# A change to a kernel

A Trainium2 kernel in raw Bass. Each change is traced through the code before it is run; then its result is given, and at the end why.

## The inputs

From the reference program:

~~~python
D_MODEL = 1024
BATCH = 1
SEQ = 512
DEPTH = 2
N_MEM = 256
EPS = 1e-6
POOL_WINDOWS = (2, 4, 8, 16)
POOL_MAX_W = max(POOL_WINDOWS)
POOL_GROUPS = len(POOL_WINDOWS)
POOL_WIDTH = D_MODEL // 2
POOL_GROUP_DIM = POOL_WIDTH // POOL_GROUPS
SGU_WIDTH = D_MODEL // 2
SGU_GROUPS = 4
SGU_GROUP_DIM = SGU_WIDTH // SGU_GROUPS
SGU_CHUNK = 128
EVEN_IN = POOL_WIDTH + 2 * SGU_WIDTH
DIL_HEADS = 8
DIL_HEAD_DIM = 64
DIL_WIDTH = DIL_HEADS * DIL_HEAD_DIM
DIL_PAIRS = ((128, 1), (512, 4), (2048, 16))
DIL_BLOCK = 128
ROPE_THETA = 500000.0
ROPE_DIM = DIL_HEAD_DIM // 4
RET_HEADS = 4
RET_HEAD_DIM = 128
RET_WIDTH = RET_HEADS * RET_HEAD_DIM
RET_CHUNK = 128
RET_THETA = 10000.0
ODD_SIZES = (DIL_WIDTH, DIL_WIDTH, DIL_WIDTH, RET_WIDTH, RET_WIDTH, RET_WIDTH, RET_WIDTH)
ODD_IN = sum(ODD_SIZES)
XATTN_HEADS = 4
XATTN_HEAD_DIM = D_MODEL // XATTN_HEADS
D_FF = -(-8 * D_MODEL // (3 * 256)) * 256
N_EVEN = (DEPTH + 1) // 2
N_ODD = DEPTH // 2
_drawn_inputs = setup_inputs
def setup_inputs(seed: int = 0) -> dict:
    key = jax.random.key(seed)
    ks = iter(jax.random.split(key, 32))
    f32 = jnp.float32
    def normal(shape, fan_in):
        return jax.random.normal(next(ks), shape, f32) * (fan_in ** -0.5)
    def gain(shape):
        return 1.0 + 0.02 * jax.random.normal(next(ks), shape, f32)
    return {
        "x": jax.random.normal(next(ks), (BATCH, SEQ, D_MODEL), f32),
        "mem": jax.random.normal(next(ks), (BATCH, N_MEM, D_MODEL), f32),
        "even_mix_norm": gain((N_EVEN, D_MODEL)),
        "even_w_in": normal((N_EVEN, D_MODEL, EVEN_IN), D_MODEL),
        "pool_w": normal((N_EVEN, POOL_GROUPS, POOL_GROUP_DIM, POOL_GROUP_DIM), POOL_GROUP_DIM),
        "pool_scale": gain((N_EVEN, POOL_WIDTH)),
        "sgu_norm": gain((N_EVEN, SGU_WIDTH)),
        "sgu_w": normal((N_EVEN, SGU_GROUPS, SGU_CHUNK, SGU_CHUNK), SGU_CHUNK),
        "sgu_b": gain((N_EVEN, SGU_GROUPS, SGU_CHUNK)),
        "even_w_out": normal((N_EVEN, POOL_WIDTH + SGU_WIDTH, D_MODEL), POOL_WIDTH + SGU_WIDTH),
        "odd_mix_norm": gain((N_ODD, D_MODEL)),
        "odd_w_in": normal((N_ODD, D_MODEL, ODD_IN), D_MODEL),
        "odd_w_out": normal((N_ODD, DIL_WIDTH + RET_WIDTH, D_MODEL), DIL_WIDTH + RET_WIDTH),
        "xattn_norm": gain((DEPTH, D_MODEL)),
        "mem_norm": gain((DEPTH, D_MODEL)),
        "xattn_wq": normal((DEPTH, D_MODEL, D_MODEL), D_MODEL),
        "xattn_wkv": normal((DEPTH, D_MODEL, 2 * D_MODEL), D_MODEL),
        "xattn_wo": normal((DEPTH, D_MODEL, D_MODEL), D_MODEL),
        "ffn_norm": gain((DEPTH, D_MODEL)),
        "ffn_w_gate_up": normal((DEPTH, D_MODEL, 2 * D_FF), D_MODEL),
        "ffn_w_down": normal((DEPTH, D_FF, D_MODEL), D_FF),
        "final_norm": gain((D_MODEL,)),
    }
def setup_inputs(seed=0):
    import zlib
    import numpy as np
    out = dict(_drawn_inputs(seed))
    spreads = {}
    factors = {'even_mix_norm': 3.057,
     'pool_scale': 4.463,
     'sgu_norm': 8.0,
     'sgu_b': 6.559,
     'odd_mix_norm': 4.555,
     'xattn_norm': 8.0,
     'mem_norm': 8.0,
     'ffn_norm': 3.24,
     'final_norm': 2.754}
    for name, (base, spread) in spreads.items():
        noise = np.random.default_rng([zlib.crc32(name.encode()), seed]).standard_normal(out[name].shape)
        drawn = base * np.exp(spread * noise) if base else spread * noise
        out[name] = __import__('jax').numpy.asarray(drawn.astype(out[name].dtype))
    for name, factor in factors.items():
        out[name] = (out[name] * factor).astype(out[name].dtype)
    return out
~~~

## The kernel

This version passes the check below. Parts that the changes do not touch are left out, as marked.

~~~python
from contextlib import ExitStack
import numpy as np
import concourse.bass as bass
from concourse import mybir
F32 = mybir.dt.float32
F32R = mybir.dt.float32r
ACT = mybir.ActivationFunctionType
ALU = mybir.AluOpType
AX = mybir.AxisListType
P = 128
D = 1024
S = 512
M = 256
KT = D // P
# ... lines 15 to 19 left out
LAYERS = 2
RING = 4
# ... lines 22 to 31 left out
PLAIN = 4
# ... lines 33 to 40 left out
FOLDS = KT // 2
# ... lines 42 to 45 left out
FOLD_SUM = {6: 1, 5: 0, 3: 2}
PLAIN_K = 16
# ... lines 48 to 62 left out
STEP_B = {1: 0, 7: 1, 6: 2, 2: 3, 4: 4, 5: 5, 3: 6}
# ... lines 64 to 76 left out
TURNED = 5
X_ORDER = (("xs", 0), ("xs", 1), ("xt", 0), ("xs", 2), ("xt", 1), ("xs", 3), ("xt", 2), ("xt", 3))
def aux_plan():
    who, at = [], {}
    def add(name, s):
        at[name] = len(who)
# ... lines 83 to 85 left out
    for layer in range(LAYERS):
# ... lines 87 to 118 left out
def program(nc, d):
    who, aux_at = aux_plan()
    with ExitStack() as ctx:
        def sem(name):
            return ctx.enter_context(nc.semaphore(name))
        def fixed(name, shape, dt=F32):
            return ctx.enter_context(nc.sbuf_tensor(name, shape, dt))
        base = (nc.sbuf_base + 31) // 32 * 32
        fixed("arena", [P, 136 * 256])
        def at(name, kib, shape, dt=F32):
            return nc.alloc_sbuf_tensor_at(name, shape, dt, offset=int(base + kib * 1024))
# ... lines 130 to 139 stand in the diff
        un = at("un", 12, [P, KT, S])
        uf_hi = at("uf_hi", 32, [P, KT, S], F32R)
        uf_lo = at("uf_lo", 48, [P, KT, S], F32R)
        s_f = [at(f"s_f{e}", 68 - 12 * e, [P, 3, S]) for e in range(2)]
# ... lines 144 to 195 left out
        hT = fixed("hT", [P, KT, S])
# ... lines 197 to 200 left out
        tmp = fixed("tmp", [P, 4, S])
        copy_1, copy_u, copy_7 = tmp[:, 2, 0:S // 2], tmp[:, 2, S // 2:S], tmp[:, 3, 0:S // 2]
# ... lines 203 to 209 left out
        sqsum = fixed("sqsum", [P, S])
        rstd_row = fixed("rstd_row", [P, S])
# ... lines 212 to 261 left out
        sq_ready = sem("sq_ready")
        sq_added = sem("sq_added")
# ... lines 264 to 304 left out
        fb_ready = sem("fb_ready")
        fbhi_ready = sem("fbhi_ready")
        fblo_ready = sem("fblo_ready")
        pre_in = sem("pre_in")
        third_in = sem("third_in")
# ... lines 310 to 315 stand in the diff
        fcopied = sem("fcopied")
        fquarter_ready = sem("fquarter_ready")
        fold_added = sem("fold_added")
        act_ready = sem("act_ready")
# ... lines 320 to 324 left out
        dve_step = sem("dve_step")
# ... lines 326 to 342 left out
        def slot_free(eng, n, i=None):
            ends, count = used[n]
            eng.wait_ge(fold_done if ends == "fold" else product_done if ends is None else acc_done if ends else unit_used,
# ... lines 346 to 418 left out
        def half(e):
            return slice(e * (S // 2), (e + 1) * (S // 2))
        def act_hi_tiles(k, n=1):
            return act_hi[:, k - PLAIN_K:k - PLAIN_K + n, :]
        def order_of(layer, i):
            return LAST_ORDER if (layer, i) == (LAYERS - 1, FOLDS - 1) else FOLD_ORDER
        def fold_at(layer, i, m):
            return 7 * (FOLDS * layer + i) + order_of(layer, i).index(m) + 1
        def fold_copy_at(layer, i, m):
            return 3 * (FOLDS * layer + i) + {1: 1, 7: 2, 6: 3}[m]
        def fold_quarter_at(layer, i, c):
            order = (11, 21, 22) if (layer, i) == (LAYERS - 1, FOLDS - 1) else (11, 22, 21)
            return 3 * (FOLDS * layer + i) + order.index(c) + 1
        def folded(layer, i):
            return 3 * (FOLDS * layer + i + 1)
        short = {F_UNIT[layer] + F_DN + j for layer in range(LAYERS) for j in range(KT)}
        def unit_cols(n):
            return slice(0, DFF - 2 * UW if n in short else UW)
        def plain_unit(layer, j):
            return F_UNIT[layer] + F_DN + j
        def fold_unit(layer, i, m=1):
            return F_UNIT[layer] + F_FOLD + 4 * i + FOLD_UNIT[m]
        def fold_number(layer, i):
            return FOLDS * layer + i
# ... lines 443 to 446 left out
        def mid_at(layer, i):
            return (FOLDS - 1) * layer + i
        def fold_bank(layer, i, m):
            e = {2: 2, 4: 1, 7: 1}.get(m, 0)
# ... lines 451 to 458 stand in the diff
            if m in (7, 5, 6):
                return fb_f[:, (7, 5, 6).index(m), :, :]
            k, c = fold_half(m)
# ... lines 462 to 475 stand in the diff
                for e in range(per):
                    mid[0] += e < per - 1
                    used.append((e == per - 1, t + j + 1 if e == per - 1 else mid[0]))
        def cols_used(t, tiles):
# ... lines 480 to 492 left out
        for layer in range(LAYERS):
# ... lines 494 to 522 left out
        def _(sp):
# ... lines 524 to 544 left out
            parts = [(out_f0[:, 0:4, :], 1, 0), (out_f0[:, 4:8, :], 2, 4), (out_f1[:, 0:2, :], 3, 8), (out_f1[:, 2:3, :], 4, 10)]
# ... lines 546 to 556 left out
        def _(act):
            def split(n, i=None):
# ... lines 559 to 565 left out
                act.activation(w_hi[:, s, c], raw[:, s, c], ACT.Copy).then_inc(hi_ready, 1)
            def residual(norm, j, gcol, t):
                act.wait_ge(acc_drained, t + 1)
                dst = sqsum[:, :] if j == 0 else tmp[:, j % 2, :]
                if j >= 3:
                    act.wait_ge(sq_added, (KT - 1) * (norm - 1) + j - 2)
                act.activation(dst, hT[:, j, :], ACT.Square).then_inc(sq_ready, 1)
                if gcol is not None:
                    dst = uf_hi if norm in (2, 5) else u_hi
# ... lines 575 to 583 left out
            def kv_hi_parts(layer, n):
                for o in kv_split_due(layer, n):
                    j = kv_tile_of(layer, o)
                    act.wait_ge(acc_drained, KV_ACC[layer] + o + 1)
                    act.activation(kv_tile(j, xk_hi, xv_hi), kv_tile(j, xk, xv), ACT.Copy).then_inc(kvhi_ready, 1)
            def y_hi_part(j, src, scale=1.0):
                act.activation(y_hi[:, j, :], src, ACT.Copy, scale=scale).then_inc(part_hi, 1)
# ... lines 591 to 594 left out
            def half_split(j, e):
                c = slice(e * (UW // 2), (e + 1) * (UW // 2))
                act.wait_ge(raw_in[j] if e else first_in[j], 16)
                act.activation(w_hi[:, j, c], raw[:, j, c], ACT.Copy).then_inc(hi_ready if e else first_hi, 1)
# ... lines 599 to 612 left out
            for j in range(KT):
# ... lines 614 to 627 left out
                if j >= 4:
                    q = j - 4
                    act.dma_start(hT[:, 2 * q:2 * q + 2, :], d["x_t"][:, 2 * q:2 * q + 2, :]).then_inc(x_in[q], 16)
# ... lines 631 to 680 left out
            def cross_attention(layer):
# ... lines 682 to 690 left out
                def turned(h):
                    for k in range(MT):
                        t = aux_at["xt", layer, h] + k
                        act.wait_ge(aux_done, t + 1)
                        act.activation(xpt_hi[:, h % 2, k, :], auxs[t % 4][:, :], ACT.Copy).then_inc(pthi_ready, 1)
                def parts(h):
# ... lines 697 to 700 left out
                def q_hi_part(j):
                    act.wait_ge(acc_drained, a0 + A_Q + j + 1)
                    act.activation(y_hi[:, j, :], xq[:, j, :], ACT.Copy).then_inc(qhi_ready, 1)
# ... lines 704 to 723 left out
            def ffn(layer):
# ... lines 725 to 733 left out
                def b_hi_part(m):
# ... lines 735 to 738 left out
                    act.activation(b_hi[:, STEP_B[m], :, :], b_raw(m), ACT.Copy).then_inc(bhi_ready, 1)
                def pair_hi(q):
# ... lines 741 to 748 left out
                    act.activation(pair_cols(w_hi, layer, q), pair_cols(raw, layer, q), ACT.Copy).then_inc(hi_ready, 2)
                def sum_hi(q):
# ... lines 751 to 754 left out
                    act.activation(s_hi[q % 2][:, b, :], s_f[q % 2][:, b, :], ACT.Copy).then_inc(shi_ready, 1)
                def copy_product(q, m):
# ... lines 757 to 759 left out
                    act.activation(pair_copy(q, m), bank_a(q)[:, :] if merged(q, m) else region_e(q) if m == 7 else region_a(q),
                                   ACT.Copy).then_inc(copied, 1)
                def low_copy(q):
# ... lines 763 to 765 left out
                    act.activation(pair_low, bank_a(q)[:, half(1)], ACT.Copy).then_inc(low_copied, 1)
                def gate_first(q):
                    act.wait_ge(quarter_ready, quarter_at(layer, q, 11))
                    act.activation(tmp[:, 0, half(0)], tmp[:, 0, half(0)], ACT.Silu).then_inc(gate_ready, 1)
# ... lines 770 to 772 left out
                def gate_second(q):
                    if q >= FIRST:
                        act.wait_ge(twelve_ready, low_at(layer, q))
                        src = tmp[:, 0, half(1)]
                    else:
                        act.wait_ge(product_done, product_at(layer, q, 3))
                        src = region_a(q)
                    act.activation(tmp[:, 0, half(1)], src, ACT.Silu).then_inc(gate_ready, 1)
                def act_hi_part(c):
# ... lines 782 to 785 left out
                    act.activation(act_hi_tiles(2 * c, 2), act_f[:, 2 * c:2 * c + 2, :], ACT.Copy).then_inc(ahi_ready, 1)
                def fold_b_hi(m):
# ... lines 788 to 792 left out
                    act.activation(fold_high(m), fold_raw(m), ACT.Copy).then_inc(fbhi_ready, 1)
                def fold_hi_part(i, m):
# ... lines 795 to 799 left out
                    act.activation(w_hi[:, n % RING, :], raw[:, n % RING, :], ACT.Copy).then_inc(hi_ready, 1)
                def fold_sum_hi(i, m):
                    if i:
                        act.wait_ge(fold_done, fold_at(layer, i - 1, m))
# ... lines 804 to 807 left out
                    elif m == 5 and i == 0:
                        act.wait_ge(pre_in, 32 * (layer + 1))
                    else:
                        act.wait_ge(lo_ready, fold_unit(layer, i, 4 if m == 3 else 7) + 1)
                    src = {6: t_mid, 5: t_pre, 3: t_last[:, :]}[m]
                    act.activation(t_hi[:, FOLD_SUM[m], :], src, ACT.Copy).then_inc(fshi_ready, 1)
# ... lines 814 to 829 stand in the diff
                        act.wait_ge(fold_done, fold_at(layer, FOLDS - 1, 5))
                    act.activation(u_hi[:, j, :], hT[:, j, :], ACT.Copy, scale=vecs[:, C_ODD + j:C_ODD + j + 1])\
                        .then_inc(uhi_ready, 1)
                for f in range(PLAIN):
# ... lines 834 to 856 left out
                for q in range(PAIRS):
# ... lines 858 to 860 left out
                    elif q % 2:
# ... lines 862 to 903 left out
                for i in range(FOLDS):
# ... lines 905 to 911 left out
                    elif layer == 0:
# ... lines 913 to 922 left out
                    elif layer == 0:
# ... lines 924 to 929 left out
                    elif layer == 0:
# ... lines 931 to 936 left out
                if layer == LAYERS - 1:
                    last_square(KT - 2, 0, 1)
                    last_square(KT - 1, 0, 2)
                    last_square(KT - 1, 1, 3)
                    last_square(KT - 2, 1, 5)
# ... lines 942 to 948 stand in the diff
                act.wait_ge(aux_free_v, freed_v(aux_at["out"] + TURNED - 1))
                act.wait_ge(rstd_ready, ROUND[6] + 2)
                for t in range(2):
                    act.activation(out_tok[:, t, :], out_tok[:, t, :], ACT.Copy, scale=rstd_tok[:, 2 + t:3 + t])\
# ... lines 953 to 955 left out
            def odd_mixer():
# ... lines 957 to 964 left out
                def partners(r, t, far):
# ... lines 966 to 968 left out
                    for q in range(0, P, far):
                        o = q + far if q // far % 2 == 0 else q - far
                        ins = act.activation(tmp[q:q + far, 2 + r % 2, :], tmp[o:o + far, r % 2, :], ACT.Copy)
                    ins.then_inc(shifted, 1)
                def dil_hi_part(r):
                    act.wait_ge(rot_ready, r + 1)
                    act.activation(dil_parts(r)[0][:, r % 4, :], turned_d[:, r % 3, :], ACT.Copy).then_inc(dhi_ready, 1)
# ... lines 976 to 982 left out
                def turned(h):
                    for e, (o, w) in enumerate(((0, 512), (512, 512), (1024, 256))):
                        t = aux_at["dt", h] + e
                        act.wait_ge(aux_done, t + 1)
                        act.activation(dpt[:, h % 2, o:o + w], auxs[t % 4][:, 0:w], ACT.Copy).then_inc(aux_free_a, 1)
# ... lines 988 to 1067 left out
        def _(pool):
# ... lines 1069 to 1073 left out
            def power(dst, src, n):
                pool.tensor_tensor(dst, src, mexp[:, 0:n], ALU.pow).then_inc(rstd_ready, 1)
# ... lines 1076 to 1078 left out
            def add_squares(norm, tiles=KT, first=1):
                for j in range(first, tiles):
                    n = (KT - 1) * (norm - 1) + j
                    pool.wait_ge(sq_ready, 8 * (norm - 1) + j + 1)
                    if j > 1:
                        pool.wait_ge(sq_added, n - 1)
                    pool.tensor_tensor(sqsum[:, :], sqsum[:, :], tmp[:, j % 2, :], ALU.add).then_inc(sq_added, 1)
            def third_sum(layer, i):
                x, y = [fold_unit(layer, i, m) for m in (1, 7)]
                pool.wait_ge(raw_in[y % RING], 16 * (y // RING + 1))
                pool.dma_start(raw[:, y % RING, :], d["weights"][x], accum_op=ALU.add).then_inc(third_in, 16)
            def first_sum(layer):
                pool.dma_start(t_pre, d["weights"][fold_unit(layer, 0, 7)]).then_inc(pre_in, 16)
                pool.wait_ge(pre_in, 32 * layer + 16)
                pool.dma_start(t_pre, d["weights"][fold_unit(layer, 0, 4)], accum_op=ALU.add).then_inc(pre_in, 16)
            def down_sums(layer):
                norm = 3 * layer + 3
                pool.wait_ge(prod_ready, PLAIN * (layer + 1))
                if layer:
                    pool.wait_ge(fslo_ready, fold_sums_at(layer - 1, FOLDS - 1, 5))
                pool.wait_ge(slo_ready, PAIRS * layer + PAIRS - 2)
# ... lines 1100 to 1109 stand in the diff
                pool.dma_start(pair_pre(q), d["weights"][pair_unit(layer, q) + 1, :, 0:512]).then_inc(first_sum_in[q % 4], 16)
            def pair_sums(layer, q):
                n = pair_unit(layer, q)
                pool.wait_ge(first_sum_in[q % 4], 32 * pre_at(layer, q) + 16)
                pool.dma_start(pair_pre(q), d["weights"][n + 1, :, 512:1024], accum_op=ALU.add)\
                    .then_inc(first_sum_in[q % 4], 16)
                pool.wait_ge(raw_in[(n + 1) % RING], 16 * ((n + 1) // RING + 1))
                pool.dma_start(raw[:, (n + 1) % RING, 512:1024], d["weights"][n, :, 0:512], accum_op=ALU.add)\
# ... lines 1118 to 1126 left out
            for g, win in enumerate(WINDOWS):
# ... lines 1128 to 1133 left out
                src, width = a_pad[:, g, :], 1
                buf = 0
                while width < win:
# ... lines 1137 to 1139 left out
                    dst = wsum[:, 2 if last else buf, :]
# ... lines 1141 to 1149 left out
                    src, buf, width = dst, 1 - buf, 2 * width
            for layer in range(LAYERS):
                if layer:
                    norm_power(3)
                    for r in range(16):
                        dst = rot_tile(r)
                        pool.wait_ge(rot_half, r + 1)
                        pool.tensor_tensor(dst, dst, tmp[:, 2 + r % 2, :], ALU.add).then_inc(rot_ready, 1)
# ... lines 1158 to 1175 left out
        def _(dve):
            chain = [0]
            def step(ins):
                chain[0] += 1
                ins.then_inc(dve_step, 1)
                return chain[0]
# ... lines 1182 to 1191 left out
            def u_lo_part(norm, j, gcol):
                hi, lo = (uf_hi, uf_lo) if norm in (2, 5) else (u_hi, u_lo)
# ... lines 1194 to 1205 left out
            def mean_to_var(norm):
# ... lines 1207 to 1209 left out
                dve.wait_ge(dve_step, n)
                dve.tensor_scalar(var_e[:, :], ssq[:, :], 1.0 / D, EPS, ALU.mult, ALU.add).then_inc(aux_free_v, 1)
            def make_row(norm):
                t = aux_at["row", norm]
                dve.wait_ge(aux_done, t + 1)
                dve.tensor_copy(rstd_row[:, :], auxs[t % 4][:, :]).then_inc(aux_free_v, 1)
                dve.wait_ge(aux_free_v, freed_v(t))
            def scaled(t, dst, sems=None, f=None):
# ... lines 1218 to 1224 left out
            def scaled_tok(t, dst, i):
                dve.wait_ge(acc_done, t + 1)
                dve.tensor_scalar(dst, acc(t)[:, :], rstd_tok[:, i:i + 1], None, ALU.mult).then_inc(acc_drained, 1)
# ... lines 1228 to 1233 left out
            def out_tile(j):
                k = aux_at["out"] + j
                if j == 0:
                    dve.wait_ge(fin_in, 16)
                    dve.wait_ge(fold_done, fold_at(1, FOLDS - 1, 7))
# ... lines 1239 to 1247 left out
            def last_scaled(e, tiles):
                k = aux_at["row", 6, e]
                dve.wait_ge(aux_done, k + 1)
                for j in tiles:
                    dst = out_f1[:, j - TURNED, :] if e else out_f0[:, j, :]
# ... lines 1253 to 1256 left out
            def residual_phase(layer, norm, a0, u0, per, gcol, with_mem=False):
                for j in range(KT):
# ... lines 1259 to 1261 left out
                    dve.tensor_tensor(hT[:, j, :], hT[:, j, :], acc(a0 + j)[:, :], ALU.add).then_inc(acc_drained, 1)
# ... lines 1263 to 1279 left out
            def kv_lo_parts(layer, n):
                for o in kv_split_due(layer, n):
                    j = kv_tile_of(layer, o)
                    dve.wait_ge(kvhi_ready, A_KV * layer + o + 1)
                    dve.tensor_tensor(kv_tile(j, xk_lo, xv_lo), kv_tile(j, xk, xv),
                                      kv_tile(j, xk_hi, xv_hi).bitcast(F32), ALU.subtract).then_inc(kvlo_ready, 1)
# ... lines 1286 to 1384 left out
            def cross_attention(layer):
# ... lines 1386 to 1428 left out
                def parts(h):
# ... lines 1430 to 1460 left out
            def ffn(layer):
# ... lines 1462 to 1486 left out
                def b_lo_part(m):
                    dve.wait_ge(bhi_ready, 7 * layer + STEP_B[m] + 1)
                    dve.tensor_tensor(b_lo[:, STEP_B[m], :, :], b_raw(m), b_hi[:, STEP_B[m], :, :].bitcast(F32),
                                      ALU.subtract).then_inc(blo_ready, 1)
                def first_sums(q):
# ... lines 1492 to 1503 left out
                    dve.wait_ge(dve_step, i)
                    return step(dve.tensor_tensor(sums[:, 1, :], sums[:, 0, :], raw[:, x, 0:512], ALU.add))
                def last_sum(q, i):
# ... lines 1507 to 1509 left out
                    dve.wait_ge(dve_step, i)
                    dve.tensor_tensor(sums[:, 2, :], sums[:, 1, :], raw[:, n % RING, 512:1024], ALU.add).then_inc(s_ready, 1)
                def pair_lo(q):
                    dve.wait_ge(hi_ready, pair_unit(layer, q) + 2)
                    dve.tensor_tensor(pair_cols(w_lo, layer, q), pair_cols(raw, layer, q),
                                      pair_cols(w_hi, layer, q).bitcast(F32), ALU.subtract).then_inc(lo_ready, 2)
                def sum_lo(q):
# ... lines 1517 to 1521 left out
                    dve.tensor_tensor(s_lo[q % 2][:, b, :], s_f[q % 2][:, b, :], s_hi[q % 2][:, b, :].bitcast(F32),
                                      ALU.subtract).then_inc(slo_ready, 1)
                def quarter(q, c):
                    f = PLAIN + 2 * (q // 2) + c // 20
                    dst = (act_f[:, f, :] if q % 2 else tmp[:, c // 20, :])[:, half(1 if c == 22 else 0)]
                    m, of = {11: (2, 1), 21: (4, 6), 22: (5, 7)}[c]
                    dve.wait_ge(product_done, product_at(layer, q, m))
                    dve.wait_ge(copied, copy_at(layer, q, of))
# ... lines 1530 to 1533 left out
                    part, copy = {11: region_c(q), 21: region_e(q), 22: region_a(q)}[c], pair_copy(q, of)
                    ins = dve.tensor_tensor(dst, part, copy[:, 0:S // 2], ALU.add)
                    if c == 22 and merged(q, 5) or c != 22 and merged(q, of):
                        low = bank_a(q)[:, half(1)] if c == 22 else copy[:, half(1)]
                        i = step(ins)
                        dve.wait_ge(dve_step, i)
                        ins = dve.tensor_tensor(dst, dst, low, ALU.add)
                    if c == 11 and merged(q, 2):
                        i = step(ins)
                        dve.wait_ge(dve_step, i)
                        ins = dve.tensor_tensor(dst, dst, bank_c(q)[:, half(1)], ALU.add)
                    ins.then_inc(quarter_ready, 1)
                def twelve(q):
                    dve.wait_ge(low_copied, low_at(layer, q))
                    dst = tmp[:, 0, half(1)] if q % 2 == 0 else act_f[:, PLAIN + q - 1, half(1)]
                    if q % 2 == 0:
                        dve.wait_ge(up_ready, third_at(layer, q - 1, 3))
                    dve.tensor_tensor(dst, region_a(q), pair_low, ALU.add).then_inc(twelve_ready, 1)
# ... lines 1552 to 1563 left out
                def up_second(q):
                    f = PLAIN + q - 1
                    dve.wait_ge(gate_ready, third_at(layer, q, 3))
                    if q >= FIRST:
                        dve.wait_ge(twelve_ready, low_at(layer, q))
                        src = act_f[:, f, half(1)]
                    else:
                        dve.wait_ge(product_done, product_at(layer, q, 3))
                        src = region_a(q)
                    dve.tensor_tensor(act_f[:, f, half(1)], src, tmp[:, 0, half(1)], ALU.mult).then_inc(up_ready, 1)
                def act_lo_part(c):
                    dve.wait_ge(ahi_ready, len(ACT_ORDER) * layer + ACT_ORDER.index(c) + 1)
                    dve.tensor_tensor(act_lo[:, 2 * c:2 * c + 2, :], act_f[:, 2 * c:2 * c + 2, :],
                                      act_hi_tiles(2 * c, 2).bitcast(F32), ALU.subtract).then_inc(act_ready, 1)
# ... lines 1578 to 1594 left out
                def fold_b_lo(m):
                    dve.wait_ge(fb_ready, 4 * layer + 4)
                    dve.wait_ge(fbhi_ready, 7 * layer + FOLD_B.index(m) + 1)
                    hi = fold_high(m).bitcast(F32)
                    dve.tensor_tensor(fold_low(m), fold_raw(m), hi, ALU.subtract).then_inc(fblo_ready, 1)
# ... lines 1600 to 1617 left out
                def fold_pre(i):
# ... lines 1619 to 1621 left out
                    dve.tensor_tensor(t_pre, t_mid, raw[:, x % RING, :], ALU.subtract).then_inc(lo_ready, 2)
                def fold_last(i):
                    if i:
                        dve.wait_ge(fold_done, fold_at(layer, i - 1, 3))
# ... lines 1626 to 1632 left out
                def fold_sum_lo(i, m):
                    dve.wait_ge(fshi_ready, fold_sums_at(layer, i, m))
                    src = {6: t_mid, 5: t_pre, 3: t_last[:, :]}[m]
                    dve.tensor_tensor(t_lo[:, FOLD_SUM[m], :], src, t_hi[:, FOLD_SUM[m], :].bitcast(F32), ALU.subtract)\
                        .then_inc(fslo_ready, 1)
                def fold_quarter(i, c):
                    norm = 3 * layer + 3
# ... lines 1640 to 1655 stand in the diff
                        j, e = 2 * i, half(1)
                        dve.wait_ge(fold_done, fold_at(layer, i, 5))
                        ins = dve.tensor_tensor(hT[:, j, e], hT[:, j, e], fold_part(layer, i, 5), ALU.add)
                    elif c == 12:
                        if (layer, i) == (LAYERS - 1, FOLDS - 1):
                            dve.wait_ge(fold_added, folded(layer, i - 1) + 4)
                        dve.wait_ge(fold_done, fold_at(layer, i, 3))
                        ins = dve.tensor_tensor(hT[:, j, e], hT[:, j, e], fold_part(layer, i, 3), ALU.add)
                    elif c == 11:
                        dve.wait_ge(fquarter_ready, fold_quarter_at(layer, i, 11))
                        dve.wait_ge(acc_drained, a0 + A_DN + KT)
                        ins = dve.tensor_tensor(hT[:, j, e], hT[:, j, e], tmp[:, 0, e], ALU.add)
                    else:
                        last = c if c != 20 else 21
                        dve.wait_ge(fquarter_ready, fold_quarter_at(layer, i, last))
                        ins = dve.tensor_tensor(hT[:, j, e], hT[:, j, e], tmp[:, 1, e], ALU.subtract)
                    ins.then_inc(fold_added, 1)
                def down_tile(j):
                    t = a0 + A_DN + j
                    dve.wait_ge(acc_done, t + 1)
                    dve.tensor_tensor(hT[:, j, :], hT[:, j, :], acc(t)[:, :], ALU.add).then_inc(acc_drained, 1)
                for f in range(PLAIN):
# ... lines 1678 to 1697 left out
                    dve.tensor_tensor(tmp[:, f % 2, :], acc(t)[:, :], rstd_row[:, :], ALU.mult).then_inc(acc_drained, 1)
# ... lines 1699 to 1711 left out
                    dve.tensor_tensor(act_f[:, f, :], acc(t + 1)[:, :], rstd_row[:, :], ALU.mult)                        .then_inc(acc_drained, 1)
# ... lines 1713 to 1865 left out
            def odd_mixer():
                a0, u0 = MIX_ACC[1], MIX_UNIT[1]
                def rotate(r):
                    dst = rot_tile(r)
# ... lines 1870 to 1876 left out
                def dil_lo_part(r):
                    dve.wait_ge(dhi_ready, r + 1)
                    hi, lo = dil_parts(r)
# ... lines 1880 to 2039 left out
        def _(pe):
# ... lines 2041 to 2091 left out
            def mean(norm):
                t = aux_at["mean", norm]
                aux_free(pe, t)
                pe.wait_ge(sq_added, (KT - 1) * norm)
# ... lines 2096 to 2244 left out
            def turn_out(j):
                k = aux_at["out"] + j
                aux_free(pe, k)
                pe.wait_ge(fold_added, folded(1, FOLDS - 2))
                for t in range(2):
                    tok = slice((2 + t) * P, (3 + t) * P)
                    ins = pe.transpose(auxs[k % 4][:, t * P:(t + 1) * P], hT[:, j, tok], ident[:, :])
                ins.then_inc(aux_done, 1)
            def last_sum(e, squares, first=False, last=False):
                k = aux_at["mean", 6, e]
                for i in range(2):
                    tok = slice((2 * e + i) * P, (2 * e + i + 1) * P)
                    ins = pe.matmul(auxs[k % 4][:, i:i + 1], squares[:, tok], mean_w[:, :], start=first and i == 0,
                                    stop=last and i == 1)
                return ins
            def last_row(e):
                k = aux_at["row", 6, e]
                aux_free(pe, k)
                pe.wait_ge(rstd_ready, ROUND[6] + 1 + e)
                for i in range(2):
                    ins = pe.transpose(auxs[k % 4][:, i * P:(i + 1) * P],
                                       rstd_tok[:, 2 * e + i:2 * e + i + 1].broadcast_to([P, P]), ident[:, :])
# ... lines 2267 to 2273 stand in the diff
                last_sum(0, tmp[:, 1, :], last=True).then_inc(aux_done, 1)
            def second_half_sum():
                pe.wait_ge(sq_ready, 8 * 5 + KT + 2)
                last_sum(1, tmp[:, 0, :], last=True).then_inc(aux_done, 1)
                last_row(1)
            def ffn(layer):
                norm = 3 * layer + 2
                u0, a0 = F_UNIT[layer], F_ACC[layer]
                def product(q, m):
                    half_unit, sums = {1: 0, 2: 1, 4: 2, 7: 3}, {5: 0, 6: 1, 3: 2}
                    if m in half_unit:
                        n, c = pair_unit(layer, q) + half_unit[m] // 2, half_unit[m] % 2 * 512
                        hi, lo = [w[:, n % RING, c:c + 512] for w in (w_hi, w_lo)]
                    else:
                        hi, lo = [w[q % 2][:, sums[m], :] for w in (s_hi, s_lo)]
# ... lines 2289 to 2309 left out
                    for k in range(4):
                        w = slice(k * P, (k + 1) * P)
                        x_h, x_l = b_hi[:, STEP_B[m], k, :], b_lo[:, STEP_B[m], k, :]
                        first = k == 0 and m in (1, 2, 7)
                        if merged(q, m):
                            pe.matmul((bank_c(q) if m == 2 else bank_a(q))[:, :], hi[:, w], b_both[:, :, STEP_B[m], k, :], start=first, stop=False,
                                      skip_group_check=True)
# ... lines 2317 to 2332 left out
                def fold(i, m, at_k=None):
                    if m in FOLD_UNIT:
                        n = fold_unit(layer, i, m)
                        pe.wait_ge(fold_lo, fold_lo_at(layer, i, m))
                        hi, lo = [w[:, n % RING, :] for w in (w_hi, w_lo)]
                    else:
                        pe.wait_ge(fslo_ready, fold_sums_at(layer, i, m))
                        hi, lo = [w[:, FOLD_SUM[m], :] for w in (t_hi, t_lo)]
                    out = fold_part(layer, i, m)
                    if i == 0:
                        pe.wait_ge(fblo_ready, 7 * layer + FOLD_ORDER.index(m) + 1)
                    if m in (1, 7, 2) and i < 2 and (i + layer) % 2 == 0:
                        pe.wait_ge(acc_drained, a0 + A_DN + {1: 5, 7: 6, 2: 7}[m])
                    if m == 1:
                        if i >= 2:
                            pe.wait_ge(fold_added, folded(layer, i - 2))
                        elif (i + layer) % 2:
                            pe.wait_ge(quarter_ready, quarters_at(layer, PAIRS - 1))
                    if m == 6:
                        pe.wait_ge(fcopied, fold_copy_at(layer, i, 1))
                    if m == 4:
                        pe.wait_ge(fcopied, fold_copy_at(layer, i, 7))
                    if m == 5:
                        pe.wait_ge(fcopied, fold_copy_at(layer, i, 6))
                    alone = (layer, i) == (LAYERS - 1, FOLDS - 1)
                    if m == 3 and alone:
                        pe.wait_ge(acc_drained, a0 + A_DN + KT)
                    elif m == 3:
                        pe.wait_ge(fquarter_ready, fold_quarter_at(layer, i, 22))
# ... lines 2362 to 2370 stand in the diff
                    ins.then_inc(fold_done, 1)
                def down_part(j, k0, k1):
                    t, n = a0 + A_DN + j, plain_unit(layer, j)
                    s = n % RING
                    if k0 == PLAIN_K:
# ... lines 2376 to 2381 left out
                    for k in range(k0, k1):
                        if j == 0:
                            pe.wait_ge(act_ready, len(ACT_ORDER) * layer + ACT_ORDER.index(k // 2) + 1)
                        w = slice((k - PLAIN_K) * P, (k - PLAIN_K + 1) * P)
                        ins = three(accs[t % 4][:, :], w_hi[:, s, w], w_lo[:, s, w], act_hi_tiles(k)[:, 0, :],
                                    act_lo[:, k, :], k == PLAIN_K, k == FT - 1)
                    if k1 == FT:
                        ins.then_inc(acc_done, 1)
                for j in range(2):
                    down_part(j, PLAIN_K, FT - 2)
                for j in range(2):
                    down_part(j, FT - 2, FT)
                for j in range(2, KT):
                    down_part(j, PLAIN_K, FT)
                for i in range(FOLDS):
                    if (layer, i) == (LAYERS - 1, FOLDS - 1):
# ... lines 2398 to 2400 left out
                if layer == LAYERS - 1:
# ... lines 2402 to 2411 left out
                    def in_last(k):
                        if k == 4:
                            last_row(0)
                        if k == 6:
                            aux_free(pe, aux_at["mean", 6, 1])
                            last_sum(1, sqsum, first=True)
                            pe.wait_ge(sq_ready, 8 * 5 + KT + 1)
# ... lines 2419 to 2596 left out
def weight_units(w):
# ... lines 2598 to 2609 left out
    def put_kv(layer):
        parts = (rows(w["xattn_wkv"][layer][:, 0:D]), cols(w["xattn_wkv"][layer][:, D:]))
        for part in parts if layer else parts[::-1]:
            put(part)
    for layer in range(LAYERS):
# ... lines 2615 to 2643 left out
def kernel(**inputs):
# ... lines 2645 to 2669 left out
    parts, half, turned = r.results[0]["out_h"], S // 2, TURNED * P
# ... lines 2671 to 2677 left out
~~~

## The check

Each version is built for the chip and then run in the instruction-level simulator with its race detector on. The run must end, and the outputs must be finite and agree with the reference within bounds. A version can fail by a data race, a semaphore race, a deadlock, NaN or inf, wrong values, a read of memory that it has not written, or a refusal by the build. The simulator fills memory that was never written with NaN and refuses most reads of bytes that still belong to an earlier tile. The race detector takes semaphore waits and drains, with what follows from them, as order. Queue order serves between TensorE's matmuls and transposes, except in the row-tile case below; on another engine it does not order a compute instruction's write after an earlier compute instruction's read, whatever the distance. It also counts as data races, when nothing orders them, two engines on one PSUM bank and 32-partition quadrant, reads included; two matmuls from different row tiles of one tiling mode into one bank and quadrant; and two Pool instructions in which different Q7 cores both read or both write the same 16 partitions, the cores being counted from each operand's start partition. A wait on an engine's compute instruction covers its earlier compute instructions. Most reads of SBUF or PSUM bytes last written under another tensor's name are refused, padding included.

## Change 1, to the kernel above

~~~diff
--- before.py
+++ after.py
@@ -130,10 +130,9 @@
         act_f = at("act_f", 0, [P, FT, S])
         act_lo = at("act_lo", 0, [P, FT, S], F32R)
         act_hi = at("act_hi", 44, [P, FT - PLAIN_K, S], F32R)
-        fold_hi = at("fold_hi", 56, [P, PLAIN_K, S], F32R)
+        fold_both = at("fold_both", 0, [P, 2, 28, S], F32R)
+        fb_both = at("fb_both", 88, [P, 2, 3, KT, S // 2], F32R)
         fb_f = at("fb_f", 88, [P, 3, KT, S // 2])
-        fb_lo = at("fb_lo", 88, [P, 3, KT, S // 2], F32R)
-        fb_hi = at("fb_hi", 112, [P, 3, KT, S // 2], F32R)
         t_lo = at("t_lo", 32, [P, 3, UW], F32R)
         t_last = at("t_last", 40, [P, UW])
         t_hi = at("t_hi", 44, [P, 3, UW], F32R)
@@ -310,6 +309,7 @@
         mem_again = sem("mem_again")
         fold_lo = sem("fold_lo")
         mid_ready = sem("mid_ready")
+        square_in = sem("square_in")
         fshi_ready = sem("fshi_ready")
         fslo_ready = sem("fslo_ready")
         fold_done = sem("fold_done")
@@ -451,8 +451,20 @@
             if m == 3 and (layer, i) == (LAYERS - 1, FOLDS - 1):
                 e = 3
             return auxs[e] if (i + layer) % 2 else accs[(F_ACC[layer] + A_DN + e) % 4]
-        def fold_part(layer, i, m):
-            return fold_bank(layer, i, m)[:, 0:S // 2]
+        def fold_part(layer, i, m, e=0):
+            return fold_bank(layer, i, m)[:, half(e)]
+        def fold_wide(layer, i):
+            return 0 < i < FOLDS - layer
+        def fold_sum_copy(layer, i, m):
+            if fold_wide(layer, i):
+                return {1: tmp[:, 2, :], 6: tmp[:, 3, :], 7: rstd_row[:, :]}[m]
+            return {1: copy_1, 6: copy_u, 7: copy_7}[m]
+        def fold_moving(m, k):
+            if m in (7, 5, 6):
+                return fb_both[:, :, (7, 5, 6).index(m), k, :]
+            return fold_both[:, :, k + (0 if m in (1, 4) else KT), half(1 if m in (3, 4) else 0)]
+        def squares_in(layer, j):
+            return 16 * (5 * layer + j)
         def fold_half(m):
             return slice(0 if m in (1, 4) else KT, KT if m in (1, 4) else 2 * KT), half(1 if m in (3, 4) else 0)
         def fold_raw(m):
@@ -462,14 +474,14 @@
             return act_f[:, k, c]
         def fold_high(m):
             if m in (7, 5, 6):
-                return fb_hi[:, (7, 5, 6).index(m), :, :]
+                return fb_both[:, 1, (7, 5, 6).index(m), :, :]
             k, c = fold_half(m)
-            return fold_hi[:, k, c]
+            return fold_both[:, 1, k, c]
         def fold_low(m):
             if m in (7, 5, 6):
-                return fb_lo[:, (7, 5, 6).index(m), :, :]
+                return fb_both[:, 0, (7, 5, 6).index(m), :, :]
             k, c = fold_half(m)
-            return act_lo[:, k, c]
+            return fold_both[:, 0, k, c]
         used, mid = [], [0]
         def rows_used(t, tiles, per=1):
             for j in range(tiles):
@@ -814,16 +826,16 @@
                 def fold_copy(i, m):
                     act.wait_ge(fold_done, fold_at(layer, i, m))
                     if i:
-                        act.wait_ge(fquarter_ready, fold_quarter_at(layer, i - 1, {1: 11, 6: 21, 7: 22}[m]))
+                        act.wait_ge(fquarter_ready, fold_quarter_at(layer, i - 1, 21))
                     else:
                         act.wait_ge(quarter_ready, quarters_at(layer, PAIRS - 1))
-                    dst = {1: copy_1, 6: copy_u, 7: copy_7}[m]
-                    act.activation(dst, fold_part(layer, i, m), ACT.Copy).then_inc(fcopied, 1)
+                    src = fold_bank(layer, i, m)[:, :] if fold_wide(layer, i) else fold_part(layer, i, m)
+                    act.activation(fold_sum_copy(layer, i, m), src, ACT.Copy).then_inc(fcopied, 1)
                 def down_square(j):
                     norm = 3 * layer + 3
                     act.wait_ge(fold_added, folded(layer, j // 2))
                     if j >= 3:
-                        act.wait_ge(sq_added, (KT - 1) * (norm - 1) + j - 2)
+                        act.wait_ge(square_in, squares_in(layer, j - 2))
                     act.activation(sqsum[:, :] if j == 0 else tmp[:, j % 2, :], hT[:, j, :], ACT.Square).then_inc(sq_ready, 1)
                 def next_hi(j):
                     if j == 0:
@@ -942,7 +954,7 @@
                     last_scale()
             def last_square(j, e, added):
                 act.wait_ge(fold_added, folded(LAYERS - 1, FOLDS - 2) + added)
-                act.wait_ge(sq_added, (KT - 1) * 5 + KT - 3)
+                act.wait_ge(square_in, squares_in(1, 5))
                 act.activation(tmp[:, j % 2, half(e)], hT[:, j, half(e)], ACT.Square).then_inc(sq_ready, 1)
             turned_rows = d["out"][:, 11 * (S // 2):].rearrange("p (t f) -> p t f", t=2)
             def last_scale():
@@ -1100,10 +1112,25 @@
                 first_sum(layer)
                 third_sum(layer, 0)
                 third_sum(layer, 1)
-                for i in range(2, FOLDS):
-                    third_sum(layer, i)
-                    add_squares(norm, 2 * i - 2, max(1, 2 * i - 4))
-                add_squares(norm, KT if layer == 0 else KT - 2, KT - 4)
+                third_sum(layer, 2)
+                square_sums(layer, 1, 2)
+                third_sum(layer, 3)
+                square_sums(layer, 2, 6)
+                if layer == 0:
+                    for j in (KT - 2, KT - 1):
+                        pool.wait_ge(sq_ready, 8 * (norm - 1) + j + 1)
+                        if j == KT - 2:
+                            pool.wait_ge(square_in, squares_in(0, 5))
+                        else:
+                            pool.wait_ge(sq_added, (KT - 1) * norm - 1)
+                        pool.tensor_tensor(sqsum[:, :], sqsum[:, :], tmp[:, j % 2, :], ALU.add)\
+                            .then_inc(sq_added, KT - 2 if j == KT - 2 else 1)
+            def square_sums(layer, j0, j1):
+                for j in range(j0, j1):
+                    if j > 1:
+                        pool.wait_ge(square_in, squares_in(layer, j - 1))
+                    pool.wait_ge(sq_ready, 8 * (3 * layer + 2) + j + 1)
+                    pool.dma_start(sqsum[:, :], tmp[:, j % 2, :], accum_op=ALU.add).then_inc(square_in, 16)
             def pair_plain(layer, q):
                 if q >= FIRST + 4:
                     pool.wait_ge(slo_ready, PAIRS * layer + q - 3)
@@ -1640,16 +1667,39 @@
                     m, of = {11: (2, 1), 21: (4, 6), 22: (5, 7)}[c]
                     if c == 11:
                         if i:
-                            dve.wait_ge(sq_added, (KT - 1) * (norm - 1) + 2 * i - 1)
+                            dve.wait_ge(square_in, squares_in(layer, 2 * i - 1))
                             dve.wait_ge(fold_added, folded(layer, i - 1))
                         else:
                             dve.wait_ge(up_ready, third_at(layer, PAIRS - 1, 3))
                     dve.wait_ge(fold_done, fold_at(layer, i, m))
                     dve.wait_ge(fcopied, fold_copy_at(layer, i, of))
-                    copy = {11: copy_1, 21: copy_u, 22: copy_7}[c]
-                    dve.tensor_tensor(tmp[:, c // 20, half(1 if c == 22 else 0)], fold_part(layer, i, m), copy, ALU.add)\
+                    wide = fold_wide(layer, i)
+                    if wide and c == 21:
+                        dve.wait_ge(fold_added, folded(layer, i - 1) + 1)
+                    dst = tmp[:, 1 if c == 22 else 0, :] if wide else tmp[:, c // 20, half(1 if c == 22 else 0)]
+                    src = fold_bank(layer, i, m)[:, :] if wide else fold_part(layer, i, m)
+                    dve.tensor_tensor(dst, src, fold_sum_copy(layer, i, of), ALU.add)\
                         .then_inc(fquarter_ready, 1)
+                def fold_add_wide(i, c):
+                    j = 2 * i + (c == 20)
+                    e = {11: half(0), 20: slice(0, S), 12: half(1)}[c]
+                    out, op = hT[:, j, e], ALU.subtract if c == 20 else ALU.add
+                    if c == 11:
+                        dve.wait_ge(fquarter_ready, fold_quarter_at(layer, i, 11))
+                        parts = [tmp[:, 0, half(h)] for h in range(2)]
+                    elif c == 20:
+                        dve.wait_ge(fquarter_ready, fold_quarter_at(layer, i, 21))
+                        out = out.rearrange("p (a t) -> p a t", a=2)
+                        parts = [tmp[:, 0:2, half(h)] for h in range(2)]
+                    else:
+                        dve.wait_ge(fold_done, fold_at(layer, i, 3))
+                        parts = [fold_part(layer, i, 3, h) for h in range(2)]
+                    k = step(dve.tensor_tensor(out, out, parts[0], op))
+                    dve.wait_ge(dve_step, k)
+                    dve.tensor_tensor(out, out, parts[1], op).then_inc(fold_added, 1)
                 def fold_add(i, c):
+                    if fold_wide(layer, i):
+                        return fold_add_wide(i, c)
                     j = 2 * i + c // 20
                     e = slice(0, S) if c == 20 else half(c % 10 - 1)
                     if c == 32:
@@ -2267,7 +2317,7 @@
                 ins.then_inc(aux_done, 1)
             def first_half_sum():
                 aux_free(pe, aux_at["mean", 6, 0])
-                pe.wait_ge(sq_added, (KT - 1) * 5 + KT - 3)
+                pe.wait_ge(square_in, squares_in(1, 5))
                 last_sum(0, sqsum, first=True)
                 pe.wait_ge(sq_ready, 8 * 5 + KT)
                 last_sum(0, tmp[:, 0, :])
@@ -2362,9 +2412,14 @@
                     for k in range(KT):
                         w = slice(k * P, (k + 1) * P)
                         x_h, x_l = fold_high(m)[:, k, :], fold_low(m)[:, k, :]
-                        pe.matmul(out, hi[:, w], x_h, start=(k == 0 and (m in (1, 2, 7) or m == 3 and alone)), stop=False,
-                                  skip_group_check=True)
-                        pe.matmul(out, hi[:, w], x_l, start=False, stop=False, skip_group_check=True)
+                        first = k == 0 and (m in (1, 2, 7) or m == 3 and alone)
+                        if fold_wide(layer, i):
+                            pe.matmul(fold_bank(layer, i, m)[:, :], hi[:, w], fold_moving(m, k), start=first, stop=False,
+                                      skip_group_check=True)
+                            out = fold_part(layer, i, m, 1)
+                        else:
+                            pe.matmul(out, hi[:, w], x_h, start=first, stop=False, skip_group_check=True)
+                            pe.matmul(out, hi[:, w], x_l, start=False, stop=False, skip_group_check=True)
                         ins = pe.matmul(out, lo[:, w], x_h, start=False, stop=(k == KT - 1), skip_group_check=True)
                         if at_k is not None:
                             at_k(k)
~~~

### Trace

1. The hunks, in diff order.
 - Tensors: `fold_hi`, `fb_lo` and `fb_hi` give way to `fold_both` [P,2,28,S] at 0 KiB and `fb_both` [P,2,3,KT,256] at 88 KiB.
 - New semaphore `square_in`.
 - Helpers: `fold_part` gains a half index; `fold_wide`, `fold_sum_copy`, `fold_moving`, `squares_in` are new; `fold_high`/`fold_low` are remapped.
 - ACT: `fold_copy` copies whole banks when wide, into `tmp[:,2]`, `tmp[:,3]`, `rstd_row`; `down_square` and `last_square` wait on `square_in`.
 - Pool: `square_sums` accumulates `tmp` into `sqsum` by DMA; layer 0 tiles 6 and 7 stay tensor adds.
 - DVE: wide quarters and `fold_add_wide`.
 - PE: `first_half_sum` wait; the fold matmul is merged to 512 columns.

2. Do the new tensors cover the old bytes? D_FF is 2816, so FT is 22 and `act_lo` spans 0–44 KiB. `fold_both` has 28 tiles of 2 KiB per half: half 0 starts at 0, half 1 at 56 KiB. Tile k of half 0 is byte-equal to `act_lo[:,k]`, and of half 1 to the old `fold_hi[:,k]`. `fb_both` half 0 is at 88 KiB, half 1 at 88+24 = 112 KiB, ending at 136 KiB, the end of the arena. Tiles 16–27 of `fold_both`, which overlie `t_lo`, `t_hi` and `fb_f`, are never indexed: `fold_moving` uses k to k+8, at most 15.

3. Is any byte read under a name that did not write it? `fold_b_hi` and `fold_b_lo` write through `fold_high`/`fold_low`, now under the new names, and the fold reads the same helpers or `fold_moving`. `fold_raw` reads `act_f` or `fb_f` before the in-place low write of that m. `down_part` reads `act_lo[:,k]` and `act_hi` for k ≥ 16, written by `act_lo_part` and `act_hi_part` under those names. The names agree.

4. Is the merged matmul legal and right? The moving operand is [P,2,256], 512 columns, steps 14336 or 6144 elements, below the 16-bit limit; the output is one 2 KiB bank. `b_both` uses the same form. Index 0 is low, so half 0 gets hi·lo and half 1 gets hi·hi. Then `out = fold_part(layer, i, m, 1)` adds lo·hi into half 1. On the next k the merged matmul names the bank afresh, so the rebinding does no harm. The Trainium skill's PSUM page says a first matmul clears the bits of the whole bank; here start occurs only for k=0, m in (1,7,2), each writing its full bank, and m=6, 5, 3 continue bank 0, m=4 bank 1. The sum of the two halves is the product.

5. `fold_wide` is true for i=1,2,3 in layer 0 and i=1,2 in layer 1; the `alone` fold stays narrow. Could the extra half of a bank hold live data? The narrow fold already wrote the same banks, and another engine that used the other half with nothing ordering it would have been a bank conflict already. `m == 1` with i ≥ 2 waits `folded(layer, i - 2)`, after the last DVE read of both halves. Nothing opens here.

6. Do wide copies overwrite a live copy? Fold 1's m=1 fills `tmp[:,2,:]`, including `copy_u` of fold 0. The wait is now `fold_quarter_at(layer, i - 1, 21)`; i−1 is at most 2, whose order is (11,22,21), so 21 is the third increment and covers all three quarters. For layer 1, i=3, narrow copies wait for fold 2's third quarter, and that also suffices.

7. `rstd_row` is now scratch. Its printed readers and its writer `make_row` are DVE instructions. The first ACT write waits for fold 0's quarter 21, a DVE instruction later than the up/gate scaling reads, so those reads are covered. The next `make_row` follows `aux_done` from a chain through squares, hence through `fold_added`, after quarter 22 read it. The final stage uses `rstd_tok` and aux banks.

8. Wide quarters: 11 writes `tmp[:,0]`, 22 writes `tmp[:,1]`, 21 writes `tmp[:,0]` again. Does 21 clobber 11? It waits `folded(layer, i - 1) + 1`, one add of this fold. The add for 12 needs m=3, which needs quarter 22, and the add for 20 needs quarter 21, so 11 is the natural first. The call order stands in lines left out; if add 11 came after quarter 21, DVE would hang on itself. The printed lines do not show that, and `last_square`'s added=1 for the first half of tile 6 agrees with 11 first.

9. Arithmetic of `fold_add_wide`, c=20: `out` is viewed as [P,2,256]; `tmp[:,0:2,half(h)]` gives row 0 (quarter 21) to token half 0 and row 1 (quarter 22) to half 1. This matches the narrow `tmp[:,1]` layout. The two adds are separated by `step` and a `dve_step` wait, as the skill's Vector page requires for same-engine read-after-write. Each instruction takes at most one PSUM input. The dropped `acc_drained` wait was made earlier on DVE by fold 0's c=11.

10. `square_in` counts: `squares_in(layer,j)` is 16(5·layer+j). Layer 0 issues j=1, then 2–5: 16…80; layer 1 reaches 96…160. Each DMA with j>1 waits for j−1, and layer 0's tail waits 80 before layer 1, so two are never in flight. The skill's DMA page warns that an accumulating DMA must have its bytes to itself: `sqsum` is first written by Square j=0, covered by `sq_ready` j+1.

11. Is `tmp[:,j%2]` reused under a DMA? Square j=3 waits for DMA 1, j=7 for DMA 5. Quarter 11 of fold 1 waits 16, of fold 2 waits for j=3 (48 in layer 0), of fold 3 for j=5 (80 or 160); 22 and 21 come later on DVE. `last_square` waits 160.

12. `sq_added` in layer 0, norm 3: it stands at 14; j=6 adds KT−2=6 to make 20, j=7 waits 20 and makes 21, and `mean(3)` wants 21. In layer 1 no increments remain; the visible norm 6 waits were moved to `square_in`. An unseen one cannot be ruled out.

13. Deadlock through Pool order: third sums 2, square 1, third sum 3, squares 2–5 is the former sequence. The later copy wait for quarter (i−1,21) depends on m=4 and copy 6 of fold i−1, earlier on PE and ACT. No cycle appears.

14. The ranking leaves no certain fault. The riskiest new access is quarter 21's second write of `tmp[:,0]`, closed by the wait on `folded(layer, i - 1) + 1`; next is `rstd_row` as a copy buffer, closed by the wait on quarter 21. The residual doubt lies in unprinted call order and waits. The forecast is a pass.

Verdict before the run: it passes the check (chance of passing: 77 in 100).

### Result

The version passed the check. It also gave the right result on a Trainium2 chip.

## Why change 1 passed

A near version failed with a data race:

~~~text
RaceCondition: Single-core race (core 0)
READ(sqsum) without proper synchronization with prior op WRITE(sqsum) which is Pool instruction #93, but this READ is only synchronized with Pool instructions through #39.
Prior Instruction I-2779 :  PL TensorTensor out=[dt.float32@sqsum_set:[[512, 128], [1, 512]]] in=[dt.float32@sqsum_set:[[512, 128], [1, 512]], dt.float32@tmp_set:[[2048, 128], [1, 512]]] op=AluOpType.add  update:S[sq_added]+=6
Current Instruction I-2781 :  PL TensorTensor wait:S[sq_ready]>=24 out=[dt.float32@sqsum_set:[[512, 128], [1, 512]]] in=[dt.float32@sqsum_set:[[512, 128], [1, 512]], dt.float32@tmp_set+512:[[2048, 128], [1, 512]]] op=AluOpType.add  update:S[sq_added]++1
~~~

From that version to this one:

~~~diff
--- before.py
+++ after.py
@@ -1122,4 +1122,6 @@
                         if j == KT - 2:
                             pool.wait_ge(square_in, squares_in(0, 5))
+                        else:
+                            pool.wait_ge(sq_added, (KT - 1) * norm - 1)
                         pool.tensor_tensor(sqsum[:, :], sqsum[:, :], tmp[:, j % 2, :], ALU.add)\
                             .then_inc(sq_added, KT - 2 if j == KT - 2 else 1)
~~~

The place that breaks most easily is the tail of layer 0 on Pool. Tiles 6 and 7 both run `pool.tensor_tensor(sqsum[:, :], sqsum[:, :], tmp[:, j % 2, :], ALU.add)`, so the second add reads what the first wrote.

`sq_added` stands at 14 after two norms of seven. The add for j=6 gives it `KT - 2`, which is 6, making 20. The add for j=7 waits for `(KT - 1) * norm - 1`, which is 7·3−1 = 20, and then makes 21, the value that `mean(3)` waits for. The replaced `add_squares` also waited 20 for j=7, through `n - 1`.

The near version lacked only the `else:` branch. Its message names exactly this pair: I-2779 with `update:S[sq_added]+=6`, then I-2781 with only `wait:S[sq_ready]>=24`. That count, 8·2+7+1, is raised by ACT squares and does not cover the Pool write (#93).

The deciding rule comes from the message: a Pool read of `sqsum` needs a wait reaching Pool's earlier write. The Trainium skill's GPSIMD page warns about partitions that a different core wrote. Here the operands cover the same 128 partitions, so it does not settle the near version on a chip, and no chip run of that version is shown.

The trace in hindsight. The forecast was right. Step 12 decided it: 14, 20 and 21 recount correctly, though it never says that the wait for 20 orders two Pool adds on `sqsum`.

Step 8 is false in "if add 11 came after quarter 21, DVE would hang on itself": add 12 needs quarter 22, which precedes 21, so add 12 could also supply the first `fold_added` count.

Step 11 is false for layer 1 in "of fold 1 waits 16": `squares_in(1, 1)` is 16·6 = 96.

Step 12's "In layer 1 no increments remain" holds for norm 6 alone: for norm 5 `residual` still waits for `sq_added` at `(KT - 1) * (norm - 1) + j - 2`, at least 29, so layer 1 must still raise it past 21.

Step 8's call order and step 12's possible unseen waits rested on left-out lines; step 5's bank argument was an inference. The passing run settles these doubts for the check.

To carry over. When part of a chain of in-place adds is moved to DMA and the rest stays as Pool instructions, check that each remaining add is ordered after the previous writer, as by a wait on its semaphore at its new count, because a wait on the other operand's producer need not cover it.
